# Division of the weight-tile high/low split among GpSimd, ScalarE and VectorE during the projection phase

A Trainium2 kernel in raw Bass, reviewed for correctness before it was run.

## The reference

~~~python
import jax, jax.numpy as jnp
from jax import lax
import numpy as np
D_MODEL = 1024
BATCH = 1
SEQ = 1024
DEPTH = 1
CTX_LEN = 256
GRID_W = 64
D_MIX = D_MODEL
GLA_WIDTH = D_MIX // 2
CONV_WIDTH = D_MIX // 4
POOL_WIDTH = D_MIX - GLA_WIDTH - CONV_WIDTH
GLA_HEADS = 4
GLA_DV = GLA_WIDTH // GLA_HEADS
GLA_DK = GLA_DV // 2
GLA_KEY_WIDTH = GLA_HEADS * GLA_DK
GATE_RANK = 16
GATE_TAU = 16.0
CHUNK = 64
CONV_K = 3
CONV_HEADS = 4
POOL_WINDOWS = (2, 4, 8, 16)
POOL_GROUP = POOL_WIDTH // len(POOL_WINDOWS)
D_FF = 4 * D_MODEL
N_MOD = 6
EPS = 1e-6
Q_OFF = 0
K_OFF = Q_OFF + GLA_KEY_WIDTH
V_OFF = K_OFF + GLA_KEY_WIDTH
G_OFF = V_OFF + GLA_WIDTH
R_OFF = G_OFF + 2 * GATE_RANK
CB_OFF = R_OFF + GLA_WIDTH
CC_OFF = CB_OFF + CONV_WIDTH
CH_OFF = CC_OFF + CONV_WIDTH
P_OFF = CH_OFF + CONV_WIDTH
IN_COLS = P_OFF + POOL_WIDTH
kernel_name = 'hybrid_gla_conv_pool_dit_trunk'
def rmsnorm(x, w):
    xf = x.astype(jnp.float32)
    y = xf * lax.rsqrt(jnp.mean(xf * xf, axis=-1, keepdims=True) + EPS)
    return (y * w.astype(jnp.float32)).astype(x.dtype)
def modulate(x, w, shift, scale):
    return rmsnorm(x, w) * (1 + scale) + shift
def adaln(cvec, w_mod, b_mod, n):
    m = jax.nn.silu(cvec) @ w_mod[:, : n * D_MODEL] + b_mod[: n * D_MODEL]
    return jnp.split(m, n, axis=-1)
def to_heads(t, h):
    b, n, w = t.shape
    return t.reshape(b, n, h, w // h).transpose(0, 2, 1, 3)
def rev(t):
    return jnp.flip(t, axis=2)
def gla_kvg(k_raw, v_raw, z_raw, gate_w, gate_b):
    k = to_heads(k_raw, GLA_HEADS).astype(jnp.float32)
    v = to_heads(v_raw, GLA_HEADS).astype(jnp.float32)
    gates = tuple(
        to_heads(jax.nn.log_sigmoid((z_raw[..., d * GATE_RANK:(d + 1) * GATE_RANK] @ gate_w[d]
                                     + gate_b[d]).astype(jnp.float32)) / GATE_TAU, GLA_HEADS)
        for d in range(2))
    return k, v, gates
def gla_chunked(q, k, v, g, s0):
    bsz, h, n, _ = q.shape
    nc = n // CHUNK
    ch = lambda t: t.reshape(bsz, h, nc, CHUNK, t.shape[-1])
    q, k, v, g = ch(q), ch(k), ch(v), ch(g)
    b = jnp.cumsum(g, axis=3)
    b_last = b[:, :, :, -1:, :]
    u = jnp.einsum('bhncd,bhnce->bhnde', k * jnp.exp(b_last - b), v)
    decay = jnp.exp(b_last[:, :, :, 0, :])
    def step(s, inp):
        u_n, a_n = inp
        return a_n[..., None] * s + u_n, s
    s_final, s_before = lax.scan(step, s0, (jnp.moveaxis(u, 2, 0), jnp.moveaxis(decay, 2, 0)))
    s_before = jnp.moveaxis(s_before, 0, 2)
    qe = q * jnp.exp(b)
    ki = k * jnp.exp(-b)
    tri = jnp.tril(jnp.ones((CHUNK, CHUNK), dtype=bool))
    a = jnp.where(tri, jnp.einsum('bhntd,bhnsd->bhnts', qe, ki), 0.0)
    o = jnp.einsum('bhnts,bhnse->bhnte', a, v) + jnp.einsum('bhntd,bhnde->bhnte', qe, s_before)
    return o.reshape(bsz, h, n, -1), s_final
def gla_final_state(k, v, g):
    gc = jnp.cumsum(g, axis=2)
    return jnp.einsum('bhnd,bhne->bhde', k * jnp.exp(gc[:, :, -1:, :] - gc), v)
def gla_bidir(q, k, v, gates, s_init):
    o_f, s_f = gla_chunked(q, k, v, gates[0], s_init[0])
    o_b, s_b = gla_chunked(rev(q), rev(k), rev(v), rev(gates[1]), s_init[1])
    return o_f + rev(o_b), (s_f, s_b)
def gla_out(o, r, norm_w):
    o = o * lax.rsqrt(jnp.mean(o * o, axis=-1, keepdims=True) + EPS) * norm_w.astype(jnp.float32)
    bsz, h, n, dv = o.shape
    o = o.transpose(0, 2, 1, 3).reshape(bsz, n, h * dv)
    return (o * jax.nn.silu(r.astype(jnp.float32))).astype(r.dtype)
def short_conv(bg, cg, hv, conv_w):
    z = cg * hv
    length = z.shape[-2]
    zp = jnp.pad(z, [(0, 0)] * (z.ndim - 2) + [(CONV_K // 2, CONV_K // 2), (0, 0)])
    y = sum(conv_w[j] * zp[..., j:j + length, :] for j in range(CONV_K))
    return bg * y
def multi_scale_pool(u, pool_w, pool_scale):
    length = u.shape[-2]
    uf = u.astype(jnp.float32)
    cs = jnp.concatenate([jnp.zeros_like(uf[..., :1, :]), jnp.cumsum(uf, axis=-2)], axis=-2)
    t = np.arange(length)
    outs = []
    for gi, w in enumerate(POOL_WINDOWS):
        lo = np.clip(t - w // 2, 0, length)
        hi = np.clip(t + w // 2, 0, length)
        sl = slice(gi * POOL_GROUP, (gi + 1) * POOL_GROUP)
        csg = cs[..., sl]
        mean = (jnp.take(csg, hi, axis=-2) - jnp.take(csg, lo, axis=-2)) / (hi - lo).astype(np.float32)[:, None]
        outs.append(mean - uf[..., sl])
    p = jnp.stack(outs, axis=-2)
    y = jnp.einsum('...lgc,gcd->...lgd', p, pool_w.astype(jnp.float32))
    y = y.reshape(y.shape[:-2] + (POOL_WIDTH,)) * pool_scale.astype(jnp.float32)
    return y.astype(u.dtype)
def mix_and_mlp(x, proj, o_gla, n_seg, g1, sh2, sc2, g2, norm2_w, gla_norm_w, conv_w, pool_w,
                pool_scale, w_out, w_mlp1, w_mlp2):
    bsz, n, _ = proj.shape
    seg = lambda t: t.reshape(bsz, n_seg, n // n_seg, t.shape[-1])
    y_gla = gla_out(o_gla, proj[..., R_OFF:CB_OFF], gla_norm_w)
    y_conv = short_conv(seg(proj[..., CB_OFF:CC_OFF]), seg(proj[..., CC_OFF:CH_OFF]),
                        seg(proj[..., CH_OFF:P_OFF]), conv_w).reshape(bsz, n, CONV_WIDTH)
    y_pool = multi_scale_pool(seg(proj[..., P_OFF:IN_COLS]), pool_w, pool_scale).reshape(bsz, n, POOL_WIDTH)
    mix = jnp.concatenate([y_gla, y_conv, y_pool], axis=-1) @ w_out
    x = x + g1 * mix
    h2 = modulate(x, norm2_w, sh2, sc2)
    return x + g2 * (jnp.square(jax.nn.relu(h2 @ w_mlp1)) @ w_mlp2)
def setup_inputs(seed: int = 0) -> dict:
    key = jax.random.key(seed)
    ks = jax.random.split(key, 20)
    f32 = jnp.float32
    nrm = lambda k, shape, s: jax.random.normal(k, shape, f32) * s
    return {
        'x': nrm(ks[0], (BATCH, SEQ, D_MODEL), 1.0),
        'c': nrm(ks[1], (BATCH, D_MODEL), 1.0),
        'ctx': nrm(ks[2], (BATCH, CTX_LEN, D_MODEL), 1.0),
        'c_ctx': nrm(ks[3], (D_MODEL,), 1.0),
        'w_mod': nrm(ks[4], (DEPTH, D_MODEL, N_MOD * D_MODEL), 0.5 * D_MODEL ** -0.5),
        'b_mod': nrm(ks[5], (DEPTH, N_MOD * D_MODEL), 0.02),
        'norm1_w': 1.0 + nrm(ks[6], (DEPTH, D_MODEL), 0.02),
        'norm2_w': 1.0 + nrm(ks[7], (DEPTH, D_MODEL), 0.02),
        'w_in': nrm(ks[8], (DEPTH, D_MODEL, IN_COLS), D_MODEL ** -0.5),
        'gla_gate_w': nrm(ks[9], (DEPTH, 2, GATE_RANK, GLA_KEY_WIDTH), GATE_RANK ** -0.5),
        'gla_gate_b': jax.random.uniform(ks[10], (DEPTH, 2, GLA_KEY_WIDTH), f32, 1.0, 5.0),
        'gla_norm_w': 1.0 + nrm(ks[11], (DEPTH, GLA_DV), 0.02),
        'conv_w': nrm(ks[12], (DEPTH, CONV_K, CONV_WIDTH), CONV_K ** -0.5),
        'pool_w': nrm(ks[13], (DEPTH, len(POOL_WINDOWS), POOL_GROUP, POOL_GROUP), POOL_GROUP ** -0.5),
        'pool_scale': 1.0 + nrm(ks[14], (DEPTH, POOL_WIDTH), 0.02),
        'w_out': nrm(ks[15], (DEPTH, D_MIX, D_MODEL), D_MIX ** -0.5),
        'w_mlp1': nrm(ks[16], (DEPTH, D_MODEL, D_FF), D_MODEL ** -0.5),
        'w_mlp2': nrm(ks[17], (DEPTH, D_FF, D_MODEL), D_FF ** -0.5),
        'final_norm_w': 1.0 + nrm(ks[18], (D_MODEL,), 0.02),
    }
def reference(x, c, ctx, c_ctx, w_mod, b_mod, norm1_w, norm2_w, w_in, gla_gate_w, gla_gate_b,
              gla_norm_w, conv_w, pool_w, pool_scale, w_out, w_mlp1, w_mlp2, final_norm_w):
    bsz, n, _ = x.shape
    rows = n // GRID_W
    xc = ctx
    for l in range(DEPTH):
        last = l == DEPTH - 1
        sh1, sc1, g1, sh2, sc2, g2 = [m[:, None, :] for m in adaln(c, w_mod[l], b_mod[l], N_MOD)]
        h = modulate(x, norm1_w[l], sh1, sc1)
        proj = h @ w_in[l]
        q = to_heads(proj[..., Q_OFF:K_OFF], GLA_HEADS).astype(jnp.float32) * GLA_DK ** -0.5
        k, v, gates = gla_kvg(proj[..., K_OFF:V_OFF], proj[..., V_OFF:G_OFF], proj[..., G_OFF:R_OFF],
                              gla_gate_w[l], gla_gate_b[l])
        if last:
            csh1, csc1 = adaln(c_ctx, w_mod[l], b_mod[l], 2)
            hc = modulate(xc, norm1_w[l], csh1, csc1)
            pc = hc @ w_in[l][:, K_OFF:R_OFF]
            kc, vc, gc = gla_kvg(pc[..., :V_OFF - K_OFF], pc[..., V_OFF - K_OFF:G_OFF - K_OFF],
                                 pc[..., G_OFF - K_OFF:], gla_gate_w[l], gla_gate_b[l])
            s_ctx = (gla_final_state(kc, vc, gc[0]), gla_final_state(rev(kc), rev(vc), rev(gc[1])))
        else:
            csh1, csc1, cg1, csh2, csc2, cg2 = adaln(c_ctx, w_mod[l], b_mod[l], N_MOD)
            hc = modulate(xc, norm1_w[l], csh1, csc1)
            pc = hc @ w_in[l]
            qc = to_heads(pc[..., Q_OFF:K_OFF], GLA_HEADS).astype(jnp.float32) * GLA_DK ** -0.5
            kc, vc, gc = gla_kvg(pc[..., K_OFF:V_OFF], pc[..., V_OFF:G_OFF], pc[..., G_OFF:R_OFF],
                                 gla_gate_w[l], gla_gate_b[l])
            s0 = jnp.zeros((bsz, GLA_HEADS, GLA_DK, GLA_DV), jnp.float32)
            oc, s_ctx = gla_bidir(qc, kc, vc, gc, (s0, s0))
            xc = mix_and_mlp(xc, pc, oc, 1, cg1, csh2, csc2, cg2, norm2_w[l], gla_norm_w[l], conv_w[l],
                             pool_w[l], pool_scale[l], w_out[l], w_mlp1[l], w_mlp2[l])
        o_lat, _ = gla_bidir(q, k, v, gates, s_ctx)
        x = mix_and_mlp(x, proj, o_lat, rows, g1, sh2, sc2, g2, norm2_w[l], gla_norm_w[l], conv_w[l],
                        pool_w[l], pool_scale[l], w_out[l], w_mlp1[l], w_mlp2[l])
    return rmsnorm(x, final_norm_w)
_drawn_inputs = setup_inputs
def setup_inputs(seed=0):
    import zlib
    import numpy as np
    out = dict(_drawn_inputs(seed))
    spreads = {}
    factors = {'norm1_w': 6.302,
     'norm2_w': 41.263,
     'gla_gate_w': 2.749,
     'gla_norm_w': 64.0,
     'pool_scale': 64.0,
     'final_norm_w': 8.427,
     'ctx': 5.58,
     'c_ctx': 8.0,
     'gla_gate_b': 3.481}
    for name, (base, spread) in spreads.items():
        noise = np.random.default_rng([zlib.crc32(name.encode()), seed]).standard_normal(out[name].shape)
        drawn = base * np.exp(spread * noise) if base else spread * noise
        out[name] = __import__('jax').numpy.asarray(drawn.astype(out[name].dtype))
    for name, factor in factors.items():
        out[name] = (out[name] * factor).astype(out[name].dtype)
    return out
~~~

## The kernel before

This version passed the check below.

Parts that the change does not touch are left out, as marked.

~~~python
from contextlib import ExitStack
import concourse.bass as bass
from concourse import mybir
F32 = mybir.dt.float32
F32R = mybir.dt.float32r
U8 = mybir.dt.uint8
U32 = mybir.dt.uint32
ALU = mybir.AluOpType
ACT = mybir.ActivationFunctionType
P = 128
D = 1024
KT = D // P
N = 1024
NC = 256
NA = N + NC
HALF = 512
HEADS, DK, DV = 4, 64, 128
CH = 64
NCH = N // CH
TT = N // P
SEG = 64
NSEG = N // SEG
PADW = SEG + 16
WINDOWS = (2, 4, 8, 16)
RANK = 16
TAU = 16.0
EPS = 1e-6
NFC = 4
CK = D
KIB = 1024
PROJ = ["V0", "V1", "V2", "V3", "K0", "K1", "Q0", "Q1", "P0", "P1", "CC0", "CH0", "CB0",
        "R0", "R1", "CC1", "CH1", "R2", "R3", "CB1"]
NPROJ = len(PROJ)
MAIN = ["G", "V0", "g0", "V1", "g1", "V2", "g2", "V3", "g3"] + PROJ[4:]
M_OF = {name: m for m, name in enumerate(MAIN)}
M_OUT = len(MAIN)
M_MLP = M_OUT + KT
T_OUT = NPROJ
T_MLP = T_OUT + KT
NSTREAM = T_MLP + 2 * NFC * KT
LO_H2 = KT
LO_HID = LO_H2 + 2 * KT
PLAN = {}
# ... lines 44 to 55 left out
HEAD_AT = (9 * 8 + 5, 11 * 8, 13 * 8 + 1, 14 * 8 + 6)
UPD_AT = (0, 0, 11 * 8 + 2, 12 * 8)
CHAIN_AT = (7 * 8 + 1, 9 * 8 - 2, 11 * 8 + 7, 12 * 8 + 7)
# ... lines 59 to 73 left out
IN_GATES = ((0, 1), (2, 3, 4), (5, 6, 7), (8, 9, 10))
MOD_SLOT = {41 + 5 * _i // 2: 11 + _i for _i in range(21)}
# ... lines 76 to 79 left out
MIX_ORDER = [0, 1, 6, 7, 4, 2, 3, 5]
NORM1_DVE = 5
H_ORDER = (4, 5, 6, 7, 0, 1, 2, 3)
H2_POOL = ((6,), (6, 0, 3))
H2_DVE = tuple(tuple(k for k in H_ORDER if k not in H2_POOL[half]) for half in range(2))
OUT_DVE = 5
OUT_ORDER = (0, 1, 5, 2, 3, 6, 4, 7)
BANKED = ("vt", "kt", "kc", "cs", "u", "A", "ns", "pl", "md")
SMALL = [(_name, _j) for _j in range(KT // 2) for _name in ("rows", "turn")]
# ... lines 89 to 91 left out
S_OF = {job: s for s, job in enumerate(SMALL)}
COLS = {}
# ... lines 94 to 99 left out
NSMALL = _at
NFIRST = COLS["inv"][0]
def hybrid_trunk(nc, wstream, wg_in, wm1, wm2, xt, ct, small_in, gw_in, out):
    ctx = ExitStack()
    with ctx:
# ... lines 105 to 115 left out
        HA = area(64 * KIB)
# ... lines 117 to 132 left out
        STATE = area(4 * P * 4)
        state = at("state", [P, HEADS, DV], F32, STATE)
        wg_parts = at("wg_parts", [P, KT, 4 * RANK], F32R, STATE)
        PM = area(NSEG * PADW)
        pmask = at("pmask", [P, NSEG, PADW], U8, PM)
        wg = at("wg", [P, KT, 32], F32, PM)
        EARLY = area(4 * KIB)
# ... lines 140 to 147 left out
        ZB = area(16 * KIB)
        ZC = area(16 * KIB)
        ZA = area(16 * KIB)
        ZD = area(8 * KIB)
        ZE = area(16 * KIB)
        ZT = area(16 * KIB)
        ZF = cursor[0]
# ... lines 155 to 187 left out
        X = at("X", [P, KT, N], F32, ZB)
        h_hi = at("h_hi", [P, KT, N], F32R, ZA)
        h_lo = at("h_lo", [P, KT, N], F32R, ZA + 32 * KIB)
        ZG = ZA + 64 * KIB
# ... lines 192 to 197 left out
        main = ctx.enter_context(nc.psum_tensor("main", [P, 2, N], F32))
        ob = ctx.enter_context(nc.psum_tensor("ob", [P, N], F32))
        sm = ctx.enter_context(nc.psum_tensor("sm", [P, 2, HALF], F32))
        def sem(name):
            return ctx.enter_context(nc.semaphore(name))
# ... lines 203 to 289 left out
        def small_freed(s):
            return small_free[s % 2], s // 2 + 1
        def stream_free(t):
            return M_OF[PROJ[t]] + 1 if t < NPROJ else M_OUT + t - NPROJ + 1
        def chunks_of(n):
# ... lines 295 to 310 left out
        def _(sp):
# ... lines 312 to 314 left out
            def load_tile(t):
                if t >= 2:
                    sp.wait_ge(split_done, t - 1)
                sp.dma_start(raw[:, t % 2, :, :].rearrange("p k c -> p (k c)"), wstream[t]).then_inc(raw_loaded[t % 2], 16)
            def load_mod(n):
                if n >= 2:
# ... lines 321 to 341 left out
            for _, _, load, n in sorted(loads, key=lambda x: (x[0], x[1], x[3])):
                load(n)
            sp.wait_ge(o_done, 2 * HEADS)
            sp.dma_start(X[:, 0:4, :], xt[0:4].rearrange("k p n -> p k n")).then_inc(x2_loaded[0], 16)
            load_tile(T_OUT + 2)
            sp.wait_ge(lo_made, KT)
            sp.dma_start(X[:, 4:8, :], xt[4:8].rearrange("k p n -> p k n")).then_inc(x2_loaded[1], 16)
            load_tile(T_OUT + 3)
            with sp.Fori(T_OUT // 2 + 2, NSTREAM // 2) as i:
                for b in range(2):
                    sp.wait_ge(split_done, i * 2 + (b - 1))
                    sp.dma_start(raw[:, b, :, :].rearrange("p k c -> p (k c)"),
                                 wstream[bass.ds(i * 2 + b, 1)].rearrange("a p c -> p (a c)")).then_inc(raw_loaded[b], 16)
            for half in range(2):
                cols = slice(half * HALF, (half + 1) * HALF)
                for k in OUT_ORDER:
                    if k < OUT_DVE:
                        sp.wait_ge(out_made, half * OUT_DVE + k + 1)
                    else:
                        sp.wait_ge(out_made_act, half * (KT - OUT_DVE) + k - OUT_DVE + 1)
                    sp.dma_start(out[k][:, cols], X[:, k, cols]).then_inc(out_stored, 16)
            sp.wait_ge(out_stored, 16 * 2 * KT)
        @block.gpsimd
        def _(pool):
            link = chain(pool, pool_chain)
            pool.wait_ge(small_in_done, 16)
            link(pool.memset(gmask[:, :], 1))
            pool.memset(gmask[:, 0:N + 1:CH], 0).then_inc(masks_made, 1)
            pool.wait_ge(wg_loaded, 16)
            hi, lo = wg_parts[:, :, 0:2 * RANK], wg_parts[:, :, 2 * RANK:4 * RANK]
            link(pool.tensor_scalar(hi, wg[:, :, :], 1.0, None, ALU.mult))
            pool.tensor_tensor(lo, wg[:, :, :], hi.bitcast(F32), ALU.subtract).then_inc(wg_split, 1)
            def split(b, n, linked):
                pool.tensor_tensor(w_hi[:, b, :, :], raw[:, b, :, :], ones.unsqueeze(1).broadcast_to([P, KT, P]),
                                   ALU.mult).then_inc(linked, 1)
                pool.wait_ge(linked, n)
                pool.tensor_tensor(w_lo[:, b, :, :], raw[:, b, :, :], w_hi[:, b, :, :].bitcast(F32),
                                   ALU.subtract).then_inc(split_done, 1)
            for t in range(NPROJ):
                pool.wait_ge(raw_loaded[t % 2], 16 * (t // 2 + 1))
                if t >= 2:
                    pool.wait_ge(tile_done, stream_free(t - 2))
                split(t % 2, t + 1, hi_made)
                if PROJ[t] == "P0":
                    pool.wait_ge(small_done, S_OF[("cs", 1)] + 1)
                    pool.wait_ge(gate_exp, HEADS)
                    pool.memset(a_f[:, :, :], 0.0)
                    pool.memset(a_b[:, :, :], 0.0)
                    pool.memset(upad[:, :, :], 0.0).then_inc(pads_made, 1)
                if t >= 2 and PROJ[t - 2] in ("P0", "P1"):
                    i = int(PROJ[t - 2][1])
                    pool.wait_ge(summed, i + 1)
                    pool.wait_ge(masks_loaded, 16)
                    y = ypool[:, i, :].rearrange("p (s t) -> p s t", t=SEG)
                    a = COLS["inv"][0] + i * SEG
                    link(pool.tensor_tensor(y, y, small[:, a:a + SEG].unsqueeze(1).broadcast_to([P, NSEG, SEG]), ALU.mult))
                    pool.tensor_tensor(y, y, upad[:, :, 9:9 + SEG], ALU.subtract).then_inc(pooled, 1)
                    if i == 1:
                        pool.wait_ge(pooled, 2)
                        pool.memset(zpad[:, :, :], 0.0).then_inc(pads_made, 1)
                if t == 0:
                    pool.wait_ge(rs1_made, 1)
                    for k in range(NORM1_DVE, KT):
                        pool.tensor_tensor(xs[:, k, :], xs[:, k, :], rs1[:, :], ALU.mult).then_inc(x_scaled_pool, 1)
                    pool.wait_ge(wg_split, 1)
                    link(pool.memset(pmask[:, :, :], 1))
                    pool.memset(pmask[:, :, 0], 0).then_inc(masks_made, 1)
            for t in (T_OUT, T_OUT + 1):
                pool.wait_ge(raw_loaded[t % 2], 16 * (t // 2 + 1))
                pool.wait_ge(tile_done, stream_free(t - 2))
                split(t % 2, t + 1, hi_made)
            def split_pairs(first, last):
                with pool.Fori(first, last) as i:
                    for b in range(2):
                        pool.wait_ge(raw_loaded[b], i * 16 + 16)
                        pool.wait_ge(tile_done, i * 2 + (b - 2 + M_OUT - T_OUT + 1))
                        split(b, i * 2 + (b + 1), hi_made)
            split_pairs(T_OUT // 2 + 1, T_MLP // 2)
            def scale_blocks(half):
                cols = slice(half * HALF, (half + 1) * HALF)
                pool.wait_ge(rs2_made, half + 1)
                for k in H2_POOL[half]:
# ... lines 424 to 426 left out
            for b in range(2):
                pool.wait_ge(raw_loaded[b], 16 * (T_MLP // 2 + 1))
                pool.wait_ge(tile_done, stream_free(T_MLP + b - 2))
                split(b, T_MLP + b + 1, hi_made)
            scale_blocks(1)
# ... lines 432 to 438 left out
        def _(pe):
# ... lines 440 to 443 left out
            def product(bank, slot, parts, order=range(KT), ready=None, after=None):
                for n, k in enumerate(order):
# ... lines 446 to 453 left out
                    if after is not None and not last:
                        after(k)
                ins.then_inc(tile_done, 1)
            def half_product(bank, slot, parts, half, order=range(KT), ready=None, within=None):
                for n, k in enumerate(order):
# ... lines 459 to 601 left out
            def gate_products(j):
# ... lines 603 to 611 left out
                for half in range(2):
                    ins = pe.matmul(main[:, m % 2, half * HALF:(half + 1) * HALF], gw_parts[:, j, :],
                                    zsb[:, half * HALF:(half + 1) * HALF], start=True, stop=True)
                ins.then_inc(tile_done, 1)
            def first_products(k):
                pe.wait_ge(h1_lo, k + 1)
# ... lines 618 to 646 left out
            for t, name in enumerate(PROJ[1:], 1):
                m = M_OF[name]
                pe.wait_ge(split_done, t + 1)
                if m <= M_OF["K1"]:
                    pe.wait_ge(*ctx_freed(m - 2))
# ... lines 652 to 661 left out
            def out_pair(m_free, t_ready, first):
                for b in range(2):
                    pe.wait_ge(split_done, t_ready + b)
                    pe.wait_ge(main_free[1 - b], m_free + b)
                    def mixed(n, k):
# ... lines 667 to 671 left out
            def last_pair(m_free, t_ready, acc_made, nth, s_out, parts, order=range(KT)):
                for b in range(2):
                    pe.wait_ge(split_done, t_ready + b)
                    pe.wait_ge(main_free[1 - b], m_free + b)
                    half_product(1 - b, b, parts, 0, order).then_inc(half_done, 1)
                half_product(1, 0, parts, 1, order,
                             within=lambda: squares_summed(acc_made, nth, s_out, 0)).then_inc(tile_done, 1)
                half_product(0, 1, parts, 1, order).then_inc(tile_done, 1)
            last_pair(KT // 2 - 1 + (M_OUT - 2) // 2 + 1, T_OUT + KT - 1, acc2_made, 0, sums2_done, mix_parts, MIX_ORDER)
            def mlp_pair(parts, m_free, t_ready, ready=None):
                for b in range(2):
                    pe.wait_ge(split_done, t_ready + b)
                    pe.wait_ge(main_free[1 - b], m_free + b)
                    product(1 - b, b, parts, ready=ready if b == 0 else None)
# ... lines 686 to 688 left out
            for b in range(2):
                pe.wait_ge(split_done, ready0 + b)
                pe.wait_ge(main_free[1 - b], free0 + b)
                half_product(1 - b, b, of_h, 0, H_ORDER, normed, None if b else
                             lambda: squares_summed(acc2_made, 0, sums2_done, 1))
            for b in range(2):
                half_product(1 - b, b, of_h, 1, H_ORDER, normed).then_inc(tile_done, 1)
            with pe.Fori(1, KT // 2) as i:
                mlp_pair(of_h, i + free0, i * 2 + ready0)
# ... lines 698 to 715 left out
        def _(act):
# ... lines 717 to 730 left out
            def copy_rows(j):
                s = S_OF[("rows", j)]
                act.wait_ge(small_done, s + 1)
                if j >= 2:
                    act.wait_ge(small_done, S_OF[("turn", j - 2)] + 1)
                act.activation(mrow[:, j % 2, :], sm[0:2, s % 2, :], ACT.Copy).then_inc(small_free[s % 2], 1)
            for k in range(KT):
                act.wait_ge(x_loaded[k], 16)
# ... lines 739 to 747 left out
            for k in range(KT):
                act.wait_ge(h1_made, k + 1)
                act.activation(a_hi[:, k, :], xs[:, k, 0:N], ACT.Copy)
                act.activation(c_hi[:, k, :], xs[:, k, N:NA], ACT.Copy).then_inc(h1_hi, 1)
                if k in (0, 2):
                    copy_rows(2 + k // 2)
                if k == 4:
                    act.wait_ge(gw_loaded, 16)
                    act.activation(gw_parts[0:64, :, :], gw[0:64, :, :], ACT.Copy)
                    act.activation(gw_parts[96:128, :, :], gw[96:128, :, :], ACT.Copy)
                    act.activation(gw_hi[64:96, :, :], gw[64:96, :, :], ACT.Copy).then_inc(gw_rounded, 1)
            def v_to_tokens(h, i):
                s = S_OF[("vt", h, i)]
                act.wait_ge(small_done, s + 1)
                if i < 2:
                    act.activation(vtok[:, 4 * i:4 * i + 4, h * DV:(h + 1) * DV],
                                   sm[:, s % 2, :].rearrange("p (t e) -> p t e", t=4), ACT.Copy).then_inc(small_free[s % 2], 1)
                else:
                    act.activation(vct0[:, h * DV:(h + 1) * DV], sm[:, s % 2, 0:DV], ACT.Copy)
                    act.activation(vct1[:, h * DV:(h + 1) * DV], sm[:, s % 2, DV:2 * DV], ACT.Copy).then_inc(small_free[s % 2], 1)
            def k_to_tokens(h, i):
                s = S_OF[("kt", h, i)]
                act.wait_ge(small_done, s + 1)
                act.activation(ktok[:, h % 2, 4 * i:4 * i + 4, :], sm[:, s % 2, :].rearrange("p (t e) -> p t e", t=4),
                               ACT.Copy).then_inc(small_free[s % 2], 1)
            def kc_to_tokens(p):
                s = S_OF[("kc", p)]
                act.wait_ge(small_done, s + 1)
                act.activation(kctok[:, 2 * p:2 * p + 2, :, :], sm[:, s % 2, :].rearrange("p (h q e) -> p h q e", h=2, q=2),
                               ACT.Copy).then_inc(small_free[s % 2], 1)
            def updates(h, n):
                s = S_OF[("u", h, n)]
# ... lines 780 to 790 left out
                a, b = (1, 4) if c[0] == 0 else (0, 4)
                act.activation(tst[DK:P, h % 2, c[a] - 1:c[b - 1]:2, :], src[DK:P, a:b], ACT.Copy).then_inc(small_free[s % 2], 1)
            def decay_states(h, i):
                act.wait_ge(states_made, 2 * (NCH - 1) * (h + 1))
# ... lines 795 to 816 left out
            def after_g():
                act.wait_ge(tile_done, 1)
                act.wait_ge(h1_made, KT)
                act.activation(zsb[0:32, 0:N], main[0:32, 0, :], ACT.Copy)
                act.activation(zsb[0:32, N:NA], ob[0:32, 0:NC], ACT.Copy).then_inc(z_copied, 1)
            def after_v(h, m):
                if h >= 1:
                    act.wait_ge(small_done, S_OF[("vt", h - 1, 2)] + 1)
                act.activation(vtmp[:, N:NA], ob[:, (m % 2) * HALF:(m % 2) * HALF + NC], ACT.Copy).then_inc(ctx_free[m % 2], 1)
                if h == 0:
                    act.wait_ge(z_copied, 1)
                    act.activation(zsb[64:96, :], zsb[0:32, :].bitcast(F32), ACT.Copy).then_inc(z_copied, 1)
                act.activation(vtmp[:, 0:N], main[:, m % 2, :], ACT.Copy).then_inc(main_free[m % 2], 1)
            def gates(j):
                m = M_OF[f"g{j}"]
                act.wait_ge(gate_min, j + 1)
                act.activation(t2[:, 0:N], main[:, m % 2, :], ACT.Abs, bias=one_col("gb", j)).then_inc(main_free[m % 2], 1)
                act.activation(t2[:, N:NA], ob[:, (m % 2) * HALF:(m % 2) * HALF + NC], ACT.Abs,
                               bias=one_col("gb", j)).then_inc(ctx_free[m % 2], 1)
                act.wait_ge(*main_freed(m))
                act.wait_ge(*ctx_freed(m))
                link(act.activation(t2[:, :], t2[:, :], ACT.Exp, scale=-1.0))
                act.activation(t2[:, :], t2[:, :], ACT.Ln, bias=col("one")).then_inc(gate_log, 1)
            def decays(j):
                act.wait_ge(gate_dif, j + 1)
                act.activation(decay[:, j, :], t2[:, CH - 1:N:CH], ACT.Exp, scale=1.0 / TAU)
                link(act.activation(qe[:, j, :], ku[:, j, :], ACT.Exp, scale=-1.0 / TAU))
                act.activation(ku[:, j, :], ku[:, j, :], ACT.Exp, scale=1.0 / TAU)
                act.activation(kuc[:, j, :], kuc[:, j, :], ACT.Exp, scale=1.0 / TAU).then_inc(gate_exp, 1)
            def after_p(i, m):
                act.wait_ge(pads_made, 1)
                if i == 1:
                    act.wait_ge(pooled, 1)
                act.activation(upad[:, :, 9:9 + SEG], main[:, m % 2, :].rearrange("p (s t) -> p s t", t=SEG),
                               ACT.Copy).then_inc(main_free[m % 2], 1)
            def after_cc(i, m):
                act.wait_ge(pads_made, 2)
                if i == 1:
                    act.wait_ge(*main_freed(M_OF["CB0"]))
                act.activation(zpad[:, :, 1:1 + SEG], main[:, m % 2, :].rearrange("p (s t) -> p s t", t=SEG),
                               ACT.Copy).then_inc(main_free[m % 2], 1)
            def after_r(h, m):
                act.wait_ge(pads_made, 2)
                if h >= 1:
                    act.wait_ge(y_gated, h)
                link(act.activation(rsig[:, :], main[:, m % 2, :], ACT.Abs))
                link(act.activation(rsig[:, :], rsig[:, :], ACT.Exp, scale=-1.0))
                act.activation(rsig[:, :], rsig[:, :], ACT.Ln, bias=col("one")).then_inc(r_log, 1)
            def sigmoid(h):
                act.wait_ge(r_min, h + 1)
                act.activation(rsig[:, :], rsig[:, :], ACT.Exp).then_inc(r_sig, 1)
            jobs["rl"] = sigmoid
            after_g()
            for t, name in enumerate(PROJ):
                for k in range(KT):
                    for job in PLAN.get((t, k), ()):
                        if job[0] in jobs:
                            jobs[job[0]](*job[1:])
                        if job == ("vt", HEADS - 1, 0):
                            decays(HEADS - 1)
                m, i = M_OF[name], int(name[-1])
                if name[:-1] in ("V", "P", "CC", "R"):
                    act.wait_ge(tile_done, m + 1)
                    {"V": after_v, "P": after_p, "CC": after_cc, "R": after_r}[name[:-1]](i, m)
                if name[:-1] == "V":
                    if i >= 1:
                        decays(i - 1)
                    gates(i)
            for n, k in enumerate(MIX_ORDER):
                if n == 0:
                    act.wait_ge(o_done, 2 * HEADS)
                if n == 2:
                    act.wait_ge(tile_done, M_OUT)
                if k < 4:
                    act.wait_ge(y_gated, k + 1)
                elif k < 6:
                    act.wait_ge(*main_freed(M_OF[f"CB{k - 4}"]))
                src, shape = mix_block(k)
                act.activation(shape(mix_parts(k)[0]), src, ACT.Copy).then_inc(mix_hi, 1)
            def residual_squares(m0, acc_made, sq_made, nth, sums_done, rs_made, between, after):
                def square(i, b):
                    act.wait_ge(main_free[1 - b], i + ((m0 + b) // 2 + 1))
                    act.wait_ge(acc_made, i * 2 + (b + 1))
                    xk = X[:, bass.ds(i * 2 + b, 1), :]
                    act.activation(sq2[:, :].unsqueeze(1), xk, ACT.Square).then_inc(sq_made, 1)
                    if nth == 0:
                        act.activation(xg[:, bass.ds(i * 2 + b, 1), :], xk, ACT.Copy,
                                       scale=gain2[:, bass.ds(i * 2 + b, 1)]).then_inc(xg_made, 1)
                with act.Fori(0, KT // 2 - 1) as i:
                    for b in range(2):
                        square(i, b)
                def square_half(k, half, s_out):
                    cols = slice(half * HALF, (half + 1) * HALF)
                    act.activation(sq2[:, cols], X[:, k, cols], ACT.Square).then_inc(s_out, 1)
                def scale_half(k, half):
                    if nth == 0:
                        cols = slice(half * HALF, (half + 1) * HALF)
                        act.activation(xg[:, k, cols], X[:, k, cols], ACT.Copy, scale=gain2[:, k:k + 1]).then_inc(xg_made, 1)
                act.wait_ge(acc_made, KT - 1)
                act.wait_ge(res_half, 2 * nth + 1)
# ... lines 917 to 942 left out
            def early_highs():
                for k in H_ORDER[:4]:
                    high(0, k)
                act.wait_ge(tile_done, M_OUT + KT)
                high(0, H_ORDER[4])
            def late_highs():
# ... lines 949 to 953 left out
            def hidden(c):
                with act.Fori(0, KT // 2) as j:
                    for b in range(2):
                        act.wait_ge(tile_done, j * 2 + (c * (2 * KT) + (M_MLP + b + 1)))
                        act.wait_ge(lo_made, j * 2 + (c * KT + (LO_HID + b - 1)))
                        act.activation(relu[:, b:b + 1, :], main[:, 1 - b:2 - b, :], ACT.Relu).then_inc(main_free[1 - b], 1)
# ... lines 960 to 965 left out
            def scale_out(half):
                cols = slice(half * HALF, (half + 1) * HALF)
                for k in range(OUT_DVE, KT):
                    act.wait_ge(out_scaled, half * (KT - OUT_DVE) + k - OUT_DVE + 1)
                    act.activation(X[:, k, cols], X[:, k, cols], ACT.Copy, scale=one_col("fw", k)).then_inc(out_made_act, 1)
            residual_squares(M_MLP + (2 * NFC - 1) * KT, acc3_made, sq3_made, 1, sums3_done, rs3_made,
                             lambda: scale_out(0), lambda: None)
            scale_out(1)
        @block.vector
        def _(dve):
# ... lines 976 to 979 left out
            link(dve.reciprocal(csig[:, :], csig[:, :]))
            tt(silu_c[:, :], csig[:, :], col("cc"), ALU.mult).then_inc(c_ready, 1)
            def modulation(j):
                s = S_OF[("turn", j)]
# ... lines 984 to 1002 left out
            def low1(k):
                dve.wait_ge(h1_hi, k + 1)
                dve.wait_ge(small_done, S_OF[("rows", 2 + k // 4)] + 1)
                tt(a_lo[:, k, :], xs[:, k, 0:N], a_hi[:, k, :].bitcast(F32), ALU.subtract)
                tt(c_lo[:, k, :], xs[:, k, N:NA], c_hi[:, k, :].bitcast(F32), ALU.subtract).then_inc(h1_lo, 1)
            modulation(1)
            dve.wait_ge(rs1_made, 1)
# ... lines 1010 to 1025 left out
            dve.wait_ge(gw_rounded, 1)
            tt(gw_parts[64:96, :, :], gw[64:96, :, :], gw_hi[64:96, :, :].bitcast(F32), ALU.subtract).then_inc(gw_split, 1)
            low1(KT - 1)
            dve.wait_ge(tile_done, 1)
            dve.tensor_copy(zsb[96:128, 0:N], main[32:64, 0, :])
            dve.tensor_copy(zsb[96:128, N:NA], ob[32:64, 0:NC])
            dve.wait_ge(z_copied, 1)
            tt(zsb[32:64, 0:N], main[0:32, 0, :], zsb[0:32, 0:N].bitcast(F32), ALU.subtract).then_inc(main_free[0], 1)
            tt(zsb[32:64, N:NA], ob[0:32, 0:NC], zsb[0:32, N:NA].bitcast(F32), ALU.subtract).then_inc(ctx_free[0], 1)
            def context_state(p):
                s = S_OF[("cs", p)]
# ... lines 1037 to 1052 left out
            def scores(h, i, d):
# ... lines 1054 to 1060 left out
                if d == 1:
                    if 2 * h + i >= 1:
                        dve.wait_ge(o_done, 2 * h + i)
                    tt(a_sum[:, :, :], a_f[:, :, :], a_b[:, :, :], ALU.add).then_inc(a_ready, 1)
                    dve.wait_ge(a_ready, 2 * h + i + 1)
            def head_sums(h, i):
                if i == 1:
                    dve.wait_ge(rso_made, 2 * (h + 1))
                    tt(y_gla(h), by_tile(ob[:, :]), by_tile(rso[:, :]), ALU.mult).then_inc(y_normed, 1)
                    dve.wait_ge(y_normed, h + 1)
            def mod_product(g):
                s = S_OF[("md", g)]
                dve.wait_ge(small_done, s + 1)
                a = COLS["bmod"][0] + (2 + g) * KT
                tt(mods[:, g, :], sm[:, s % 2, 0:KT], small[:, a:a + KT], ALU.add).then_inc(small_free[s % 2], 1)
                dve.wait_ge(*small_freed(s))
                if g == 2:
                    link(stt(out=gain2[:, :], in0=mods[:, 2, :], scalar=1.0, in1=col("n2"), op0=ALU.add, op1=ALU.mult))
            jobs = {"cs": context_state, "ch": chain_states, "A": scores, "ns": head_sums, "md": mod_product}
            def gates(j):
                m = M_OF[f"g{j}"]
                dve.wait_ge(tile_done, m + 1)
                ts(t1[:, 0:N], main[:, m % 2, :], one_col("gb", j), 0.0, ALU.add, ALU.min)
                ts(t1[:, N:NA], ob[:, (m % 2) * HALF:(m % 2) * HALF + NC], one_col("gb", j), 0.0, ALU.add,
# ... lines 1085 to 1098 left out
                tt(ku[b, j, :], t2[b, 0:N], t1[b, 0:N], ALU.subtract)
                tt(kuc[b, j, :], t2[b, N:NA], t1[b, N:NA], ALU.subtract).then_inc(gate_dif, 1)
                dve.wait_ge(gate_dif, j + 1)
            def add_modulation(n):
# ... lines 1103 to 1135 left out
                                            data0=pmask[:, :, :].rearrange("p s t -> p (s t)"),
                                            data1=upad[:, :, :].rearrange("p s t -> p (s t)"), initial=0.0,
                                            op0=ALU.mult, op1=ALU.add))
                y = ypool[:, i, :].rearrange("p (s t) -> p s t", t=SEG)
                for r in range(2):
                    rows, w = slice(64 * r, 64 * r + 64), WINDOWS[2 * i + r]
                    last = tt(y[rows], cpad[rows, :, 8 + w // 2:8 + w // 2 + SEG], cpad[rows, :, 8 - w // 2:8 - w // 2 + SEG],
                              ALU.subtract)
                last.then_inc(summed, 1)
            def after_ch(i, m):
                dve.wait_ge(*main_freed(M_OF[f"CC{i}"]))
                z = zpad[:, :, 1:1 + SEG]
                tt(z, z, main[:, m % 2, :].rearrange("p (s t) -> p s t", t=SEG), ALU.mult).then_inc(main_free[m % 2], 1)
                dve.wait_ge(*main_freed(m))
                y = yconv[:, i, :].rearrange("p (s t) -> p s t", t=SEG)
                link(ts(y, zpad[:, :, 0:SEG], one_col("cw", 3 * i), None, ALU.mult))
                for j in (1, 2):
                    link(stt(out=y, in0=zpad[:, :, j:j + SEG], scalar=one_col("cw", 3 * i + j), in1=y,
                             op0=ALU.mult, op1=ALU.add))
            def after_cb(i, m):
                tt(yconv[:, i, :], main[:, m % 2, :], yconv[:, i, :], ALU.mult).then_inc(main_free[m % 2], 1)
            def log_sigmoid(h):
                m = M_OF[f"R{h}"]
                dve.wait_ge(tile_done, m + 1)
                dve.wait_ge(r_log, h + 1)
                stt(out=rsig[:, :], in0=main[:, m % 2, :], scalar=0.0, in1=rsig[:, :], op0=ALU.min,
                    op1=ALU.subtract).then_inc(r_min, 1)
            def gated(h):
                m = M_OF[f"R{h}"]
                dve.wait_ge(r_sig, h + 1)
                tt(rsig[:, :], main[:, m % 2, :], rsig[:, :], ALU.mult).then_inc(main_free[m % 2], 1)
                dve.wait_ge(*main_freed(m))
                stt(out=y_gla(h), in0=y_gla(h), scalar=col("gnw"), in1=by_tile(rsig[:, :]), op0=ALU.mult,
                    op1=ALU.mult).then_inc(y_gated, 1)
            def low_mix(n):
                dve.wait_ge(mix_hi, n + 1)
                src, shape = mix_block(MIX_ORDER[n])
                hi, lo = mix_parts(MIX_ORDER[n])
                tt(shape(lo), src, shape(hi.bitcast(F32)), ALU.subtract).then_inc(lo_made, 1)
            jobs.update({"rl": log_sigmoid, "rg": gated})
            after = {"K": after_k, "Q": after_q, "P": after_p, "CH": after_ch, "CB": after_cb}
            for t, name in enumerate(PROJ):
                for k in range(KT):
                    for job in PLAN.get((t, k), ()):
                        if job[0] in jobs:
                            jobs[job[0]](*job[1:])
                    if KT * t + k in MOD_SLOT:
                        add_modulation(MOD_SLOT[KT * t + k])
                m, i = M_OF[name], int(name[-1])
                if name == "P0":
                    dve.wait_ge(pads_made, 1)
                if name == "CB1":
                    low_mix(0)
                    low_mix(1)
                if name[:-1] in after:
                    dve.wait_ge(tile_done, m + 1)
                    after[name[:-1]](i, m)
                if name[:-1] == "V":
                    gates(i)
            for n in range(2, KT):
                low_mix(n)
            def residual(m0, g, acc_made, sq_made, nth, between, after):
                dve.memset(acc2[:, :], 0.0).then_inc(acc_made, 1)
                dve.wait_ge(acc_made, 1)
                def add(i, b):
                    dve.wait_ge(tile_done, i * 2 + (m0 + b + 1))
                    xk = X[:, bass.ds(i * 2 + b, 1), :]
                    stt(out=xk, in0=main[:, 1 - b:2 - b, :], scalar=mods[:, g, bass.ds(i * 2 + b, 1)], in1=xk,
                        op0=ALU.mult, op1=ALU.add).then_inc(main_free[1 - b], 1)
                    dve.wait_ge(sq_made, i * 2 + (b + 1))
                    tt(acc2[:, :], acc2[:, :], sq2[:, :], ALU.add).then_inc(acc_made, 1)
                    dve.wait_ge(acc_made, i * 2 + (b + 2))
                with dve.Fori(0, KT // 2 - 1) as i:
                    for b in range(2):
                        add(i, b)
                def add_half(k, half, s_out):
                    cols = slice(half * HALF, (half + 1) * HALF)
                    stt(out=X[:, k, cols], in0=main[:, (k + 1) % 2, cols], scalar=mods[:, g, k:k + 1], in1=X[:, k, cols],
                        op0=ALU.mult, op1=ALU.add).then_inc(s_out, 1)
                def sum_half(half):
                    cols = slice(half * HALF, (half + 1) * HALF)
                    dve.wait_ge(sq_made, KT - 1 + half)
                    tt(acc2[:, cols], acc2[:, cols], sq2[:, cols], ALU.add).then_inc(acc_made, 1)
                dve.wait_ge(half_done, 2 * nth + 1)
                add_half(KT - 2, 0, res_half)
# ... lines 1221 to 1223 left out
                between()
                dve.wait_ge(tile_done, m0 + KT - 1)
                add_half(KT - 2, 1, main_free[1])
                sum_half(1)
                after()
                dve.wait_ge(tile_done, m0 + KT)
                add_half(KT - 1, 1, main_free[0])
            dve.wait_ge(x2_loaded[0], 16)
            dve.wait_ge(x2_loaded[1], 16)
            def scale(half, k):
                cols = slice(half * HALF, (half + 1) * HALF)
                dve.wait_ge(xg_made, xg_count(k, half))
                tt(xg[:, k, cols], xg[:, k, cols], rs2[:, cols], ALU.mult).then_inc(h2_scaled, 1)
            def low(half, n):
                k = H_ORDER[n]
                cols = slice(half * HALF, (half + 1) * HALF)
                dve.wait_ge(hid_hi, half * KT + n + 1)
                stt(out=h_lo[:, k, cols], in0=xg[:, k, cols], scalar=mods[:, 1, k:k + 1],
                    in1=h_hi[:, k, cols].bitcast(F32), op0=ALU.add, op1=ALU.subtract).then_inc(lo_made, 1)
            def first_blocks():
                dve.wait_ge(rs2_made, 1)
# ... lines 1245 to 1265 left out
            def hidden(c):
                with dve.Fori(0, KT // 2) as j:
                    for b in range(2):
                        dve.wait_ge(hid_hi, j * 2 + (c * KT + (2 * KT + b + 1)))
                        r = relu[:, b:b + 1, :]
                        tt(r, r, r, ALU.mult).then_inc(hid_sq, 1)
                        dve.wait_ge(hid_sq, j * 2 + (c * KT + (b + 1)))
                        tt(a_lo[:, bass.ds(j * 2 + b, 1), :], r, a_hi[:, bass.ds(j * 2 + b, 1), :].bitcast(F32),
                           ALU.subtract).then_inc(lo_made, 1)
            with dve.Fori(0, NFC - 1) as c:
                hidden(c)
                with dve.Fori(0, KT // 2) as j:
                    for b in range(2):
                        dve.wait_ge(tile_done, j * 2 + c * (2 * KT) + (M_MLP + KT + b + 1))
                        xk = X[:, bass.ds(j * 2 + b, 1), :]
                        stt(out=xk, in0=main[:, 1 - b:2 - b, :], scalar=mods[:, 3, bass.ds(j * 2 + b, 1)], in1=xk,
# ... lines 1282 to 1292 left out
def kernel(**inputs):
# ... lines 1294 to 1353 left out
    args = [nc.dram_tensor(k, v.shape, mybir.dt.from_np(v.dtype), kind="ExternalInput").ap() for k, v in arrays.items()]
    out = nc.dram_tensor("out", (KT, P, N), F32, kind="ExternalOutput").ap()
# ... lines 1356 to 1359 left out
~~~

## The change

Each streamed weight tile is split into a rounded float32r high part and a low remainder so the matmuls can recover fp32 accuracy. GpSimd made both parts for every tile. For projection tiles 2 to 19 the change gives the high part to ScalarE (`weight_high`) and the subtraction to VectorE (`weight_low`), one tile ahead of the product. GpSimd keeps tiles 0 and 1, the output and MLP tiles, and its pooling work, with `hi_made` and `split_done` still counting tiles.

~~~diff
--- before.py
+++ after.py
@@ -377,12 +377,11 @@
                 pool.wait_ge(linked, n)
                 pool.tensor_tensor(w_lo[:, b, :, :], raw[:, b, :, :], w_hi[:, b, :, :].bitcast(F32),
                                    ALU.subtract).then_inc(split_done, 1)
             for t in range(NPROJ):
-                pool.wait_ge(raw_loaded[t % 2], 16 * (t // 2 + 1))
-                if t >= 2:
-                    pool.wait_ge(tile_done, stream_free(t - 2))
-                split(t % 2, t + 1, hi_made)
+                if t < 2:
+                    pool.wait_ge(raw_loaded[t % 2], 16 * (t // 2 + 1))
+                    split(t % 2, t + 1, hi_made)
                 if PROJ[t] == "P0":
                     pool.wait_ge(small_done, S_OF[("cs", 1)] + 1)
                     pool.wait_ge(gate_exp, HEADS)
                     pool.memset(a_f[:, :, :], 0.0)
@@ -864,11 +863,18 @@
                 act.activation(rsig[:, :], rsig[:, :], ACT.Ln, bias=col("one")).then_inc(r_log, 1)
             def sigmoid(h):
                 act.wait_ge(r_min, h + 1)
                 act.activation(rsig[:, :], rsig[:, :], ACT.Exp).then_inc(r_sig, 1)
+            def weight_high(t):
+                act.wait_ge(raw_loaded[t % 2], 16 * (t // 2 + 1))
+                act.wait_ge(tile_done, stream_free(t - 2))
+                act.wait_ge(split_done, t - 1)
+                act.activation(w_hi[:, t % 2, :, :], raw[:, t % 2, :, :], ACT.Copy).then_inc(hi_made, 1)
             jobs["rl"] = sigmoid
             after_g()
             for t, name in enumerate(PROJ):
+                if 2 <= t + 1 < NPROJ:
+                    weight_high(t + 1)
                 for k in range(KT):
                     for job in PLAN.get((t, k), ()):
                         if job[0] in jobs:
                             jobs[job[0]](*job[1:])
@@ -1171,11 +1177,17 @@
                 dve.wait_ge(mix_hi, n + 1)
                 src, shape = mix_block(MIX_ORDER[n])
                 hi, lo = mix_parts(MIX_ORDER[n])
                 tt(shape(lo), src, shape(hi.bitcast(F32)), ALU.subtract).then_inc(lo_made, 1)
+            def weight_low(t):
+                dve.wait_ge(hi_made, t + 1)
+                tt(w_lo[:, t % 2, :, :], raw[:, t % 2, :, :], w_hi[:, t % 2, :, :].bitcast(F32),
+                   ALU.subtract).then_inc(split_done, 1)
             jobs.update({"rl": log_sigmoid, "rg": gated})
             after = {"K": after_k, "Q": after_q, "P": after_p, "CH": after_ch, "CB": after_cb}
             for t, name in enumerate(PROJ):
+                if 2 <= t + 1 < NPROJ:
+                    weight_low(t + 1)
                 for k in range(KT):
                     for job in PLAN.get((t, k), ()):
                         if job[0] in jobs:
                             jobs[job[0]](*job[1:])
~~~

## The check

The check is the build for the chip, then a run in the instruction-level simulator with its race detector on. The run must end, and the outputs must be finite and agree with the reference within bounds. The ways it can end:

A. it passes
B. a data race: two accesses to the same memory (SBUF, PSUM or DRAM) that nothing orders, a PSUM bank conflict among them
C. a semaphore race: a wait that different increments can meet, or an increment or clear that is not ordered with a wait and can change what the wait sees
D. deadlock or hang: instructions wait on each other for ever, whether the build finds the cycle, the simulator stops, or the run times out
E. NaN or inf turns up in an output or on the way
F. wrong values: finite, but they differ from the reference by more than the check allows
G. a read of memory that was never written or still holds another tile's data, or an access out of bounds
H. the build refuses the kernel: no space, an operand or instruction that the hardware rules do not allow, or a check of the builder such as low-precision accumulation
I. the chip stops the program with an error

## The review, before the run

**Semaphore ownership (highest risk).** Before the change, GpSimd alone incremented `hi_made` and `split_done`, so the n-th increment always meant tile n-1. Now `hi_made` comes from GpSimd (tiles 0, 1), ScalarE (2 to 19) and GpSimd again (20 on). `split_done` goes GpSimd, VectorE, GpSimd. Counts carry tile identity only if each handover is ordered.

**Handover at 19/20.**
- ScalarE runs `weight_high(19)` at the start of its iteration 18.
- GpSimd reaches `for t in (T_OUT, T_OUT + 1)` with no split of its own since tile 1. For tile 20 it waits for `raw_loaded[0]` and `tile_done >= stream_free(18)`, which is M_OF["R3"]+1 = 24.
- The visible PE waits for tile 18 need `split_done >= 19`, meaning tile 18's split. The main bank it reuses was freed by CH1, two tiles back. Neither covers tile 19's split.
- SP's load of tile 20 also waits only for `split_done >= 19`.
- So ScalarE's increment for tile 19 and GpSimd's for tile 20 are unordered. VectorE's `dve.wait_ge(hi_made, t + 1)` with t = 19 wants 20, and either increment can supply it.
- GpSimd's own wait for 21 needs both high parts. Its following `split_done` increment is still unordered with VectorE's for tile 19.
- PE's `split_done >= 20` for CB1 and SP's same threshold for reloading `raw[:, 1]` can therefore be met by the wrong tile.

**Handover at 1/2.**
- After split(0), GpSimd scales x blocks and makes `pmask` before split(1), which waits for `hi_made >= 2`.
- ScalarE's tile 2 waits for `tile_done >= 2`, `split_done >= 1` and the tile 2 load. Its preceding `gates(0)` depends on g0, which comes before V1 in `MAIN`. None of these requires split(1).
- ScalarE's increment could therefore be the second one, releasing GpSimd before its own high part lands.
- `act.wait_ge(split_done, t - 1)` covers the previous use of the same buffer, not the neighbouring tile.

**Likely timing.** Tile 18 has three split terms over eight blocks and two halves, about 48 matmuls of 512 columns. ScalarE needs roughly three R activations plus one copy. The intended increments probably arrive first, so values would probably be right. Arrival order is not an ordering edge, however. The kernel elsewhere keeps separate counters for unordered producers (`out_made` and `out_made_act`, `x_scaled_pool`). `main_free` is shared, but PE's waits serialise it.

**Buffers within tiles 2 to 19: safe.** ScalarE overwrites `w_hi` after PE finished tile t-2 and after `split_done >= t - 1`. VectorE writes `w_lo` after `hi_made`, which carries the same edges. SP reloads `raw` after the low part, which follows the high part.

**Deadlock.** Iteration t of ScalarE and VectorE now needs `raw` tile t+1 and PE's tile t-1. PE's tile t-1 needs only work from earlier iterations, so the visible waits have no cycle. Two hidden places matter.
- SP must issue `load_tile(t+1)` before a modulation load that waits on a VectorE slot in iteration t. The old prefetch already wanted it earlier.
- The `rg` jobs must not lie one iteration after the `after_r` that waits for `y_gated`.

**GpSimd running ahead.** The pooling steps keep `summed` and `pooled`. The `a_f`, `a_b` and `upad` memsets lose the implicit wait on tile 6 but keep `small_done` for cs1 and `gate_exp >= HEADS`. A hidden alias is possible but unlikely.

**Numerics and legality: safe.** An ACT Copy into float32r is already used for `a_hi`. The remainder is computed from the stored high part, so rounding differences cancel. VectorE's inputs share partitions, and no PSUM is involved.

**Least trust:** the shared `hi_made` and `split_done` at the two changes of owner. Closing them needs separate semaphores, or waits that the neighbouring tile's split has finished.

Chances: A 0.16, B 0.06, C 0.67, D 0.07, E 0.01, F 0.01, G 0.01, H 0.01, I 0.00.
Forecast: C.

## The result

The version failed with a semaphore race.

~~~text
SemaphoreRace: Activation (I-4076) increments semaphore 130:hi_made from 2 to 3 and is not ordered after Pool (I-329)'s wait for it >= 2, which can be met by Pool (I-327) (incremented it to 2) and also by this update: on hardware the wait may pass after either.
~~~

## The repair

A later version passed the same check. Against the failing version:

~~~diff
--- before.py
+++ after.py
@@ -399,18 +399,19 @@
                         pool.wait_ge(pooled, 2)
                         pool.memset(zpad[:, :, :], 0.0).then_inc(pads_made, 1)
                 if t == 0:
                     pool.wait_ge(rs1_made, 1)
                     for k in range(NORM1_DVE, KT):
                         pool.tensor_tensor(xs[:, k, :], xs[:, k, :], rs1[:, :], ALU.mult).then_inc(x_scaled_pool, 1)
                     pool.wait_ge(wg_split, 1)
                     link(pool.memset(pmask[:, :, :], 1))
                     pool.memset(pmask[:, :, 0], 0).then_inc(masks_made, 1)
+            pool.wait_ge(split_done, T_OUT)
             for t in (T_OUT, T_OUT + 1):
                 pool.wait_ge(raw_loaded[t % 2], 16 * (t // 2 + 1))
                 pool.wait_ge(tile_done, stream_free(t - 2))
                 split(t % 2, t + 1, hi_made)
             def split_pairs(first, last):
                 with pool.Fori(first, last) as i:
                     for b in range(2):
                         pool.wait_ge(raw_loaded[b], i * 16 + 16)
                         pool.wait_ge(tile_done, i * 2 + (b - 2 + M_OUT - T_OUT + 1))
@@ -861,19 +862,19 @@
                 link(act.activation(rsig[:, :], main[:, m % 2, :], ACT.Abs))
                 link(act.activation(rsig[:, :], rsig[:, :], ACT.Exp, scale=-1.0))
                 act.activation(rsig[:, :], rsig[:, :], ACT.Ln, bias=col("one")).then_inc(r_log, 1)
             def sigmoid(h):
                 act.wait_ge(r_min, h + 1)
                 act.activation(rsig[:, :], rsig[:, :], ACT.Exp).then_inc(r_sig, 1)
             def weight_high(t):
                 act.wait_ge(raw_loaded[t % 2], 16 * (t // 2 + 1))
                 act.wait_ge(tile_done, stream_free(t - 2))
-                act.wait_ge(split_done, t - 1)
+                act.wait_ge(split_done, t)
                 act.activation(w_hi[:, t % 2, :, :], raw[:, t % 2, :, :], ACT.Copy).then_inc(hi_made, 1)
             jobs["rl"] = sigmoid
             after_g()
             for t, name in enumerate(PROJ):
                 if 2 <= t + 1 < NPROJ:
                     weight_high(t + 1)
                 for k in range(KT):
                     for job in PLAN.get((t, k), ()):
                         if job[0] in jobs:
~~~

## Which parts matter

Each of these was run through the same check:

- only the part of the repair at lines 408 to 408 (from `for t in (T_OUT, T_OUT + 1):`) of the failing version: failed with a semaphore race, as before
- only the part of the repair at lines 870 to 870 (from `act.wait_ge(split_done, t - 1)`) of the failing version: failed with a semaphore race ("SemaphoreRace: Pool (I-349) increments semaphore 130:hi_made from 20 to 21 and is not ordered after DVE (I-5562)'s wait for it >= 20, which can be met by Activation (I-4482) (incremented it to 20) and also by this update: on hardware the wait may pass after either.")

## Why

**What the counts meant.** Before the change, GpSimd made every increment of `hi_made` and `split_done`. The count therefore named the tile: `hi_made` at n meant that the high parts of tiles 0 to n-1 existed. After the change, GpSimd increments `hi_made` for tiles 0 and 1, ScalarE for tiles 2 to 19, and GpSimd again from tile 20. A count names a tile only if each change of owner is ordered.

**The reported race, tiles 1 and 2.** For t = 1, GpSimd runs `split(t % 2, t + 1, hi_made)`. This issues the high part with `.then_inc(linked, 1)` and then `pool.wait_ge(linked, n)` with n = 2.

ScalarE's `weight_high(2)` waits for three things:
- `raw_loaded[0]` at 32, where SP's load of tile 2 itself needs only `split_done >= 1`;
- `tile_done >= stream_free(0)`, which is M_OF["V0"] + 1 = 2;
- `act.wait_ge(split_done, t - 1)`, which is `split_done >= 1`, so tile 0's low part.

None of these needs tile 1's split. ScalarE's increment can therefore be the second one, and GpSimd's wait for 2 can pass on it. In the simulated order GpSimd's increment came first ("which can be met by Pool (I-327) (incremented it to 2)") and ScalarE took the count from 2 to 3. The checker objects because nothing forces that order.

**The second race, tiles 19 and 20.** VectorE's `dve.wait_ge(hi_made, t + 1)` wants 20 for t = 19. The 20th increment should be ScalarE's. GpSimd's high part of tile 20 waits for `raw_loaded[0]` and `tile_done >= stream_free(18)` = 24. Tile 18's product needs `split_done >= 19`, which is not tile 19's split. With only the ScalarE line repaired, the tool reports this place: Pool takes `hi_made` "from 20 to 21" without being ordered after DVE's wait for 20.

**The repair.** `act.wait_ge(split_done, t)` makes `weight_high(2)` wait for `split_done >= 2`. Only GpSimd's two subtractions can supply that. VectorE's first increment needs `hi_made >= 3`, which needs ScalarE's own tile 2 increment. GpSimd's second subtraction follows its wait for 2, so ScalarE's increment now follows that wait.

`pool.wait_ge(split_done, T_OUT)` wants 20. GpSimd has supplied two and is waiting, so VectorE must supply all eighteen, tile 19's included. That last one follows VectorE's wait for `hi_made >= 20`. GpSimd's tile 20 increments of both counters then come after it.

Both lines add real ordering, so they cure the fault and do not merely silence the check. The runs of parts show that both are needed: the GpSimd line alone failed as before, and the ScalarE line alone failed at 19/20. The repair has no other lines.

**Not settled.** No message names `split_done`. By the code it had the same gap at 19/20: GpSimd's tile 20 subtraction was not ordered with VectorE's tile 19 subtraction. No run isolates whether `weight_high` needs the stronger threshold for t of 3 and above. There the previous `hi_made` increment comes earlier in ScalarE's own program, so it may not (not run). No run shows wrong values.

## On a chip

It could do harm at 19/20: engines run independently and meet only through semaphores (the Trainium skill, "Trainium Architecture — The Big Picture"), so VectorE, released by GpSimd's increment, could subtract a `w_hi` that ScalarE has not finished. At 1/2 the harm through `hi_made` is less certain: there GpSimd reads back its own output on the same partitions, and the skill's "GPSIMD Engine Reference" reports stale reads only across different cores. Nothing shown says that the timing on a chip ever reaches either order; the tool says only that the wait may pass after either.

## The review in hindsight

The forecast was right, and the review named both places before the run. The deciding step was to stop reading the counts as tile numbers: "Counts carry tile identity only if each handover is ordered." It then listed the waits of `weight_high(2)` and the `gates(0)` before it, found that "None of these requires split(1)", and noted that `act.wait_ge(split_done, t - 1)` "covers the previous use of the same buffer, not the neighbouring tile". That is the reported race, and it is also the line that the repair changes.

The 19/20 handover, which the review placed first, is what the tool reports once the ScalarE line alone is repaired. The closing remark that the cure is separate semaphores or "waits that the neighbouring tile's split has finished" matches the repair's two waits.

It was also right not to rest on the estimate that the intended increments would arrive first. In the simulated order they did, and the check still failed. Its statements about `split_done` at 19/20 fit the code, but no tool message tests them.

## What to carry to other kernels

When work moves from one engine to another but keeps its counting semaphore, list the owner of every increment and examine each change of owner. For each wait on n that one owner's increment is meant to meet, check that the next owner's first increment cannot come before that increment; a wait that only guards reuse of the same buffer two tiles back need not give this order. Check the change back as well as the change over: here each needed its own wait, and repairing either one alone still failed. A simulated run in which the right increment arrives first does not prove the order.
